# A change to a kernel

A Trainium2 kernel in raw Bass. Each change is traced through the code before it is run; then its result is given, and at the end why.

## The inputs

From the reference program:

~~~python
D_MODEL = 1024
BATCH = 1
SEQ = 256
DEPTH = 2
DEC_BATCH = 8
DEC_SEQ = 1
PAST_LEN = 2048
PAGE_SIZE = 128
S5_WIDTH = D_MODEL // 2
S5_GROUP = 16
S5_GROUPS = S5_WIDTH // S5_GROUP
S5_STATE = 64
GDN_HEAD_DIM = 128
GDN_WIDTH = D_MODEL // 2
GDN_HEADS = GDN_WIDTH // GDN_HEAD_DIM
GDN_CONV = 4
GDN_CHUNK = 64
QKV_WIDTH = 3 * GDN_WIDTH
D_FF = (7 * D_MODEL) // 2
N_EXPERTS = 8
TOP_K = 2
N_DENSE = (DEPTH + 1) // 2
N_MOE = DEPTH // 2
N_MOD = 6
NORM_EPS = 1e-6
L2_EPS = 1e-6
IN_SIZES = (S5_WIDTH, QKV_WIDTH, GDN_WIDTH, GDN_HEADS, GDN_HEADS, D_MODEL, D_MODEL)
IN_COLS = S5_WIDTH + QKV_WIDTH + GDN_WIDTH + 2 * GDN_HEADS + 2 * D_MODEL
kernel_name = 'hybrid_s5_gdn_adaln_moe_step'
~~~

The reference program's inputs, by name, type and shape:

~~~text
x_prompt: float32 [1, 256, 1024]
x_sample: float32 [8, 1, 1024]
c_prompt: float32 [1, 1024]
c_sample: float32 [8, 1024]
state_s5_re: float32 [2, 8, 32, 64]
state_s5_im: float32 [2, 8, 32, 64]
state_gdn: float32 [2, 8, 4, 128, 128]
state_conv: float32 [2, 8, 3, 1536]
g_mix: float32 [2, 1024]
g_ffn: float32 [2, 1024]
g_final: float32 [1024]
w_ada: float32 [2, 1024, 6144]
b_ada: float32 [2, 6144]
w_in: float32 [2, 1024, 4616]
s5_lambda_re: float32 [2, 32, 64]
s5_lambda_im: float32 [2, 32, 64]
s5_log_dt: float32 [2, 32]
s5_b_re: float32 [2, 32, 64, 16]
s5_b_im: float32 [2, 32, 64, 16]
s5_c_re: float32 [2, 32, 16, 64]
s5_c_im: float32 [2, 32, 16, 64]
s5_d: float32 [2, 512]
w_s5_glu: float32 [2, 512, 2048]
gdn_conv_w: float32 [2, 4, 1536]
gdn_a_log: float32 [2, 4]
gdn_dt_bias: float32 [2, 4]
gdn_norm_w: float32 [2, 128]
w_gdn_out: float32 [2, 512, 1024]
w_out: float32 [2, 1024, 1024]
w_ffn_gate_up: float32 [1, 1024, 7168]
w_ffn_down: float32 [1, 3584, 1024]
w_router: float32 [1, 1024, 8]
b_router: float32 [1, 8]
w_exp_gate_up: float32 [1, 8, 1024, 7168]
w_exp_down: float32 [1, 8, 3584, 1024]
~~~

## The kernel

This version passes the check below. Parts that the changes do not touch are left out, as marked.

~~~python
import math
from contextlib import ExitStack
import numpy as np
import concourse.bass as bass
from concourse import mybir
ALU = mybir.AluOpType
ACT = mybir.ActivationFunctionType
AX = mybir.AxisListType
F32 = mybir.dt.float32
F32R = mybir.dt.float32r
I32 = mybir.dt.int32
P = 128
D = 1024
SEQ = 256
NB = 8
N = SEQ + NB
KD = D // P
DEPTH = 2
S5W = D // 2
# ... lines 20 to 24 left out
QT = 3 * NH
TAPS = 4
HALF = SEQ // 2
NC = SEQ // HALF
FF = 7 * D // 2
FT = FF // P
NE = 8
CAP = 128
PASSES = -(-N // CAP)
# ... lines 34 to 37 left out
ADA_T = 6 * D // P
# ... lines 39 to 54 left out
CH = 512
# ... lines 56 to 58 left out
for _n, _w in (("g_mix", KD), ("g_ffn", KD), ("b_ada", ADA_T), ("s5_d", UT), ("conv_w", TAPS * QT), ("gdn_w", 1),
               ("lam_re", JT), ("lam_im", JT), ("log_dt", JT), ("a_log", NH), ("dt_bias", NH), ("g_final", KD),
               ("b_router", NE), ("quad", 4)):
# ... lines 62 to 66 left out
def trunk_program(nc, x_in, c_in, cols_in, masks_in, iota_in, sel_in, bpk_in, cpk_in, bt_in, s5s_in, gdn_in, conv_in,
                  wab_in, wr_in, w_in, y_out, s5_out, gdnp_out, gdns_out, conv_out):
    with ExitStack() as ctx:
        def sb(name, shape, dt=F32):
            return ctx.enter_context(nc.sbuf_tensor(name, shape, dt))
        sems = {}
        def sem(name):
            if name not in sems:
                sems[name] = ctx.enter_context(nc.semaphore(name))
            return sems[name]
        xT = sb("xT", [P, KD, N])
# ... lines 78 to 89 left out
        selw = sb("selw", [P, NE, NE])
        ones = sb("ones", [P, P])
        cT = sb("cT", [P, KD, 32])
        mods = sb("mods", [P, DEPTH, ADA_T, 1 + NB])
# ... lines 94 to 98 left out
        wr = sb("wr", [P, KD, NE])
# ... lines 100 to 102 left out
        tmp = sb("tmp", [P, 2, N])
        ssb = tmp[:, 1, :]
# ... lines 105 to 115 left out
        ini = sb("ini", [P, 4])
        rt = sb("rt", [P, 3, NE])
        rtx = sb("rtx", [P, 12, NE])
        pick = sb("pick", [P, 2, 3, NE + 2])
        cnt = sb("cnt", [1, 1], I32)
        ywt = sb("ywt", [P, 1])
        bank = [ctx.enter_context(nc.psum_tensor(f"bank{b}", [P, 512], F32)) for b in range(8)]
# ... lines 123 to 151 left out
        xsq = cv[:, 0:KD, :]
        mats = {}
        for i, names in enumerate(("decT vn", "dec y", "ln vb", "lnT", "att", "e", "eT", "p", "pT", "kbg nwT", "kg", "qg")):
# ... lines 155 to 163 left out
        sg = tmp
# ... lines 165 to 169 left out
        gsplit = [(over(f"ghi{i}", [P, SLOT * P], a, b), over(f"glo{i}", [P, SLOT * P], c, e))
                  for i, (a, b, c, e) in enumerate(pairs)]
        hth, htl = over("hth", [P, 3, D], slab_at, 0), over("htl", [P, 3, D], where(bpk), 0)
        acc = cv[:, 0:KD, :]
# ... lines 174 to 179 left out
        yh = over("yh", [P, D], arena_at, at_e + 4 * CH)
        yl = over("yl", [P, D], slab_at, QT * (3 + N) + KD * N + 4)
        dcT = over("dcT", [P, N], arena_at, at_e + 4 * CH + D)
        dsel = over("dsel", [P, 3, PAIR], arena_at, at_e + 4 * CH + D + N)
        dw = ar(at_e + 4 * CH + D + N + 3 * PAIR, 3, CAP)
        iota = ar(at_e + 4 * CH + D + N + 3 * PAIR + 3 * CAP, PASSES * CAP)
        def col(l, name, i=0, w=None):
            at, width = COLS[name]
            return cols[:, l, at + i:at + i + (width - i if w is None else w)]
# ... lines 189 to 192 left out
        def open_bank(pe, name, readers=1):
# ... lines 194 to 199 left out
            return bank[b]
        def filled(eng, name):
            b, n, _ = group[name]
            eng.wait_ge(full[b], n)
            return bank[b]
# ... lines 205 to 235 left out
        count = {}
        def then(eng, ins, name):
            count[name] = count.get(name, 0) + 1
            ins.then_inc(sem(name), 1)
            eng.wait_ge(sem(name), count[name])
        def takes(eng, ins, name):
            gives(ins, name)
            b, _, n = group[name]
            eng.wait_ge(free[b], n)
        LOADS = ("x", "c", "cols", "masks", "iota", "sel", "s5s", "conv0", "wab", "wr")
        for b in range(8):
            sem(f"full{b}")
        ld = {n: sem(f"in_{n}") for n in LOADS}
        block = ctx.enter_context(nc.Block())
        WARM = {("ffn", 0): 11, ("mix", 1): 7, ("ffn", 1): 12}
        TURN = 6
        LAG = SPL - 1
# ... lines 253 to 258 stand in the diff
            return b[:, :].rearrange("p (a b) -> p a b", b=PAIR)
        def rounds_of(eng, body):
# ... lines 261 to 267 stand in the diff
                with eng.Fori(1, PASSES) as a:
                    body.begin(a * (NE + 1), a * (NP + 1), a)
# ... lines 270 to 276 stand in the diff
        def turned_after(m):
            return [c for c in range(NCH) if m == KD * (c + 1) + TURN + SPL]
        Y_AFTER = [7, 11, 15]
        def out_at(l, i):
            return (MIX1_END if l else MIX0_END) - OUT_S + i
        def units(step):
            steps = list(UNITS)
            at = sum(UNITS[s] for s in steps[:steps.index(step)])
            return range(at, at + UNITS[step])
        def ada_ends(l):
            n = len(ADA_IN[l])
            return [2 * -(-ADA_S * (i + 1) // (2 * n)) - 1 for i in range(n)]
        def count_rms(tag):
            return {("mix", 0): 1, ("ffn", 0): 2, ("mix", 1): 3, ("ffn", 1): 4, ("end", 0): 5}[tag]
        @block.tensor
        def _(pe):
            def rms(tag):
                if tag == ("mix", 0):
                    pe.wait_ge(sem("ones_done"), 1)
                ps = open_bank(pe, ("rms",) + tag)
                for k in range(KD):
                    pe.wait_ge(sem("sq_done"), KD * (count_rms(tag) - 1) + k + 1)
                    ins = pe.matmul(ps[:, 0:N], ones[:, :], xsq[:, k, :], start=k == 0, stop=k == KD - 1)
# ... lines 300 to 302 left out
                if tag in WARM:
                    name = ("warm",) + tag
                    ps = open_bank(pe, name, 0)
                    for i in range(WARM[tag]):
                        ins = pe.matmul(ps[:, 0:N], ones[:, :], xT[:, i % KD, :], start=True, stop=True)
# ... lines 308 to 323 left out
            def bu(l, i):
                ps = [open_bank(pe, ("bu", l, 2 * i + h)) for h in range(2)]
                for slot in range(2):
                    if slot:
                        pe.wait_ge(sem("bu_half"), 2 * (UT * l + i + 1))
                    for c in range(2):
                        for odd, w in ((0, abk), (1, bpk)):
                            for h in range(2):
                                a = 32 * (2 * slot + h)
                                o = (2 * slot + c) * HALF
                                ins = pe.matmul(ps[h][:, o:o + HALF], w[a:a + 32, i, c, :],
                                                uT[a:a + 32, i, odd:SEQ:2], start=odd == 0, stop=odd == 1)
# ... lines 336 to 366 left out
            def ada_slots(n):
                for _ in range(n):
# ... lines 369 to 372 left out
                    for jj in range(2):
# ... lines 374 to 376 left out
                        ins = pe.matmul(bank[7][32 * j:32 * j + 32, :], cT[:, at // 2, :],
# ... lines 378 to 393 left out
            def mixer(l):
# ... lines 395 to 426 left out
                for j in range(1, S5_STEPS, 2):
# ... lines 428 to 434 left out
                    if j - 2 in ends:
                        ada_turn(*ADA_IN[l][ends.index(j - 2)])
                    if j in Y_AFTER:
                        s5_y(l, Y_AFTER.index(j))
# ... lines 439 to 462 left out
            def out_product(ps, i, b, xh, xl, first, last, begins, frees):
                hi, lo = gsplit[i % len(gsplit)]
                for n, (w, x) in enumerate(((hi, xh), (lo, xh), (hi, xl))):
# ... lines 466 to 508 left out
            def s5_y(l, i):
# ... lines 510 to 514 left out
                pe.matmul(ps[:, 0:SEQ:2], kbd[:, i, :], uT[:, i, 0:SEQ:2], start=True, stop=False)
                for c in range(2):
                    for jj in range(4):
                        j = 4 * i + jj
                        pe.matmul(ps[32 * jj:32 * jj + 32, 0:SEQ:2], cka[:, j, c, :], st[:, j % 8, c, 0:HALF],
                                  start=False, stop=c == 1)
                for c in range(2):
                    for jj in range(4):
                        j = 4 * i + jj
                        pe.matmul(ps[32 * jj:32 * jj + 32, 1:SEQ:2], ckk[:, j, c, :], st[:, j % 8, c, 1:1 + HALF],
                                  start=c == 0, stop=c == 1)
                for c in range(2):
                    for jj in range(4):
                        j = 4 * i + jj
                        ins = pe.matmul(ps[32 * jj:32 * jj + 32, SEQ:N], cpk[:, j, c, :], s5s[:, l, j, c, :],
# ... lines 530 to 540 left out
            def token_sums(name, squares, n):
                ps = open_bank(pe, name)
                for g in range(3):
                    m = P if g < 2 else NB
                    for i in range(n):
                        ins = pe.matmul(ps[0:m, n * g + i:n * g + i + 1], squares[:, i, P * g:P * g + m], ones[:, 0:1],
                                        start=True, stop=True)
                close(ins, name)
            def gdn(l, fill):
# ... lines 550 to 606 left out
                for s in range(3):
                    for c in range(NC):
                        taken(pe, ("p", l, c) if s == 0 else ("xT", l, s - 1, c))
                        pe.wait_ge(sem("lev_done"), NC * (3 * l + s) + c + 1)
                        batch4(("yl", l, s, c), one(at("eT", c), at("p", c)))
                    fill(f"yl{s}")
                    for c in range(NC):
                        taken(pe, ("yl", l, s, c))
                        if s < 2:
                            batch4(("x", l, s, c), one(at("pT", c), at("y", c)))
                        batch4(("xT", l, s, c), one(at("y", c), at("pT", c)))
                    fill(f"x{s}")
                for c in range(NC):
                    taken(pe, ("xT", l, 2, c))
# ... lines 621 to 649 left out
            def gdn_samples(l, fill):
# ... lines 651 to 658 left out
                close(pe.matmul(ps[:, 0:2 * hb], ones[0:NB, :], dg[:, :, :, :].rearrange("p a h b -> p (a h b)"),
                                start=True, stop=True), name)
                for h in range(NH):
# ... lines 662 to 666 left out
                    for b in range(NB):
                        i = h % 2 * NB + b
                        ins = pe.matmul(ps[:, 2 * i:2 * i + 2], s0[:, h * NB + b, :], cv[:, h:h + NH + 1:NH, SEQ + b],
# ... lines 670 to 674 left out
                close(pe.matmul(ps[:, 0:hb], ones[:, :], sx[:, 0, 0:hb], start=True, stop=True), name)
# ... lines 676 to 702 left out
            def split_product(o, part, xh, xl, first, last, begins):
                wh, wl = part(whi), part(wlo)
                for n, (w, x) in enumerate(((wh, xh), (wl, xh), (wh, xl))):
# ... lines 706 to 709 left out
            def dense():
                drained()
                BODY = 4 * RING
                with pe.Fori(0, UP_S // BODY) as it:
                    for s in range(BODY):
# ... lines 715 to 718 left out
                        for k in range(KD):
                            if s == 0:
                                pe.wait_ge(sem("hl_done"), k + 2)
                            ins = split_product(bank[2 * (f % 2) + half][:, 0:N],
# ... lines 723 to 726 left out
                for m in range(KD):
                    if m >= 2:
                        pe.wait_ge(sem("down_taken"), m - 1)
                    for k in range(FT):
# ... lines 731 to 736 left out
                        ins = split_product(bank[4 + m % 2][:, 0:N], lambda t: t[:, s % SPL, i * P:(i + 1) * P],
                                            ahi[:, k, :], alo[:, k, :], k == 0, k == FT - 1, i == 0)
                    ins.then_inc(sem("down_full"), 1)
                pe.wait_ge(sem("down_taken"), KD)
                stream.pos += FFN_S
            def experts_setup():
# ... lines 743 to 745 left out
                for k in range(KD):
                    pe.wait_ge(sem("h_act"), 2 * KD + k + 1)
                    for g in range(3):
                        m = P if g < 2 else NB
                        ins = pe.matmul(ps[g][0:m, 0:NE], hT[:, k, P * g:P * g + m], wr[:, k, :],
# ... lines 751 to 763 left out
                for g in range(4):
                    m = P if g != 2 else NB
                    o = ps[0:m, 8 * g:8 * g + 8]
                    for a in range(min(g, 3)):
                        ka = P if a < 2 else NB
                        ins = pe.matmul(o, ones[0:ka, 0:m], rt[0:ka, a, :], start=a == 0, stop=g == 3 and a == 2)
# ... lines 770 to 773 left out
            class Experts:
                def gather(self, i, pg, sets=2):
                    if i == 0:
                        pe.wait_ge(sem("dsel_done"), pg * 1 + 1)
                    if i >= sets:
                        pe.wait_ge(sem("gh_done"), pg * 4 + (i - sets + 1))
                        pe.wait_ge(sem("gl_done"), pg * 4 + (i - sets + 1))
                    for m in (2 * i, 2 * i + 1):
                        for part, src in enumerate((hth, htl)):
                            for t in range(3):
                                ins = pe.matmul(bank[2 * (i % sets) + part][:, PAIR * (m % 2):PAIR * (m % 2) + PAIR],
                                                src[:, t, m * P:(m + 1) * P], dsel[:, t, :], start=t == 0, stop=t == 2)
                    ins.then_inc(sem("gather_full"), 1)
                def combine(self, m, g):
                    if m == 0:
                        pe.wait_ge(sem("ye_done"), g * 2 + 2)
                    pe.wait_ge(sem("down_taken"), g * KD + (KD + m - 1))
                    pe.matmul(bank[4 + m % 2][:, 0:N], yh[:, m * P:(m + 1) * P], dcT[:, :], start=True, stop=False)
                    pe.matmul(bank[4 + m % 2][:, 0:N], yl[:, m * P:(m + 1) * P], dcT[:, :],
                              start=False, stop=True).then_inc(sem("down_full"), 1)
# ... lines 794 to 802 stand in the diff
                base = FFN_S
                if sub == 0:
                    pe.wait_ge(sem("gh_done"), pg * 4 + 4)
                    pe.wait_ge(sem("gl_done"), pg * 4 + 4)
                mine = slice(CAP * sub, CAP * sub + CAP)
                def turn(c):
                    pe.wait_ge(sem("act_done"), q * NCH + (FT + 1 + c + 1))
                    if c == 0:
                        pe.wait_ge(sem("dcT_done"), q * 1 + 1)
                    if c >= 2:
                        pe.wait_ge(sem("turned_done"), q * NCH + (c - 1))
                    for t in range(CH // P):
                        ins = pe.transpose(bank[4 + c % 2][:, CAP * t:CAP * t + CAP], erow[0:CAP, c % 2, t * P:(t + 1) * P],
                                           ident[0:CAP, 0:CAP])
                    ins.then_inc(sem("turned_full"), 1)
                for s in range(UP_S):
                    c, k = s // KD, s % KD
                    pe.wait_ge(sem("lo_done"), q * FFN_S + (base + s + 1))
# ... lines 821 to 823 left out
                    o = [bank[2 * (c % 2) + half][0:CAP, :] for half in range(2)]
                    for n, (x, part) in enumerate(((gh, 0), (gh, 1), (gl, 0))):
                        for half in range(2):
                            ins = pe.matmul(o[half], x[:, k, mine], w[part][:, CH * half:CH * half + CH],
# ... lines 828 to 836 left out
                    if s == DCT:
                        pe.wait_ge(sem("dw_done"), g * 3 + 3)
                        pe.wait_ge(sem("down_taken"), g * KD + 2 * KD - 1)
                        for t in range(3):
                            m = P if t < 2 else NB
                            ins = pe.transpose(bank[4][0:CAP, P * t:P * t + m], dw[0:m, t, :], ident[0:m, 0:m])
                        ins.then_inc(sem("dcT_full"), 1)
                for s in range(DOWN_S):
# ... lines 845 to 849 left out
                    for n, (x, part) in enumerate(((eh, 0), (eh, 1), (el, 0))):
                        for half in range(2):
                            ins = pe.matmul(bank[6 + half][0:CAP, :], x[:, s, :], w[part][:, CH * half:CH * half + CH],
                                            start=s == 0 and n == 0, stop=s == FT - 1 and n == 2)
                            if n == 0 and half == 0:
                                ins.then_inc(sem("spl_used"), 1)
                            if s == FT - 1 and n == 2:
                                ins.then_inc(sem("ye_full"), 1)
                    if s == TURN:
                        turn(NCH - 1)
                    if sub and UP_S + s in GATHER:
                        self.gather(GATHER.index(UP_S + s), pg + 1)
            mixer(0)
            rms(("ffn", 0))
            dense()
            mixer(1)
            rms(("ffn", 1))
            experts_setup()
            rounds_of(pe, Experts())
            for k in range(KD):
                pe.wait_ge(sem("sq_done"), KD * (count_rms(("end", 0)) - 1) + k + 1)
                ins = pe.matmul(bank[0][:, 0:N], ones[:, :], xsq[:, k, :], start=k == 0, stop=k == KD - 1)
            ins.then_inc(sem("end_full"), 1)
        @block.sync
        def _(sp):
            def segment(n0, n1, before, gone, each):
                def load(n, at=None):
                    sp.dma_start(ring[:, n % RING, :], w_in[n if at is None else at]).then_inc(landed[n % RING], 16)
                for n in range(n0, n0 + RING):
                    before(n - RING)
                    load(n)
                whole = (n1 - n0 - RING) // RING
                with sp.Fori(0, whole) as i:
                    for r in range(RING):
                        sp.wait_ge(sem(gone), i * RING + (each + r + 1))
                        load(n0 + RING + r, i * RING + (n0 + RING + r))
                for n in range(n0 + RING * (whole + 1), n1):
                    sp.wait_ge(sem(gone), each + n - n0 - RING + 1)
                    load(n)
            def mixer_slot(l, n0, n1):
                def wait(n):
                    if n == n1 - 1:
                        filled(sp, ("wo", l, KD - 1))
                    else:
                        sp.wait_ge(used, (MIX0_END - 1) * l + n - n0 + 1)
# ... lines 895 to 921 left out
            for e in range(1, NE):
# ... lines 923 to 925 left out
            with sp.If(most > CAP):
                with sp.Fori(1, PASSES) as a:
                    with sp.Fori(0, NE) as e:
                        expert_weights(a * NE + e, e, 0, FFN_S)
# ... lines 930 to 934 left out
        def _(act):
            act.dma_start(cT[:, :, :], c_in).then_inc(ld["c"], 16)
            act.dma_start(cols[:, :, :], cols_in).then_inc(ld["cols"], 16)
            act.dma_start(xT[:, :, :], x_in).then_inc(ld["x"], 16)
            act.dma_start(masks[:, :, :], masks_in).then_inc(ld["masks"], 16)
            act.wait_ge(sem("ones_done"), 1)
            act.activation(rstd[:, 0:1], ones[:, 0:1], ACT.Silu)
# ... lines 942 to 944 left out
            def squares(done=None, n=0):
                for k in range(KD):
                    if done:
                        act.wait_ge(sem(done), n + k + 1)
                    act.activation(xsq[:, k, :], xT[:, k, :], ACT.Square).then_inc(sem("sq_done"), 1)
            def root_next():
                act.activation(ini[:, 0:1], ones[:, 0:1], ACT.Sqrt)
# ... lines 952 to 954 left out
            def shift(l, at, n):
                for k in range(KD):
                    act.wait_ge(sem("h_scaled"), KD * ((0, 2, 3)[n]) + k + 1)
                    act.activation(hT[:, k, 0:SEQ], hT[:, k, 0:SEQ], ACT.Identity,
                                   bias=mods[:, l, at + k, 0:1]).then_inc(sem("h_act"), 1)
            def ada_copy(n):
# ... lines 961 to 963 left out
                act.activation(adas[:, :], bank[7][:, :], ACT.Copy).then_inc(sem("ada_copied"), 1)
            def unit(l, u):
# ... lines 966 to 968 left out
                else:
# ... lines 970 to 974 left out
                    gives(act.activation(tmp[:, m % 2, :], ps[:, 0:N], ACT.Sigmoid), name)
            def mixer(l):
# ... lines 977 to 980 left out
                squares("x_ffn" if l else None)
# ... lines 982 to 986 left out
                for m in range(UT + S5_STEPS):
# ... lines 988 to 998 left out
                    if UT <= m < UT + QT:
                        taken(act, name)
                        act.activation(cv[:, m - UT, 0:SEQ], raw[:, m - UT, 0:SEQ], ACT.Copy,
# ... lines 1002 to 1018 left out
                    if m >= UT and m - UT in ada_ends(l):
                        ada_copy(ADAS.index(ADA_IN[l][ada_ends(l).index(m - UT)]) + 1)
# ... lines 1021 to 1057 left out
                for s in range(3):
                    if s:
                        fill(f"x{s - 1}")
                    for c in range(NC):
                        name = ("yl", l, s, c)
                        ps = filled(act, name)
                        gives(act.activation(mats["y"][c], ps[:, :].rearrange("p (h t) -> p h t", h=NH), ACT.Copy), name)
                    fill(f"yl{s}")
# ... lines 1066 to 1084 left out
                ada_copy(ADAS.index(ADA_LATE[l]) + 1)
# ... lines 1086 to 1108 left out
            def outward(l):
# ... lines 1110 to 1113 left out
                for i, (k0, k1) in enumerate(((0, 1), (1, 3), (3, 5))):
# ... lines 1115 to 1133 left out
            act.activation(hh[:, :, SEQ:N], hT[:, :, SEQ:N], ACT.Copy).then_inc(sem("hh_done"), 1)
            for k in range(KD):
                act.wait_ge(sem("h_scaled"), KD + k + 1)
                act.activation(hh[:, k, 0:SEQ], hT[:, k, 0:SEQ], ACT.Identity,
                               bias=mods[:, 0, 24 + k, 0:1]).then_inc(sem("hh_done"), 1)
# ... lines 1139 to 1143 left out
            def dense_tile(it, f):
                act.wait_ge(sem("up_full"), it * (BODY // 2) + (f + 1))
                act.wait_ge(sem("act_done"), it * (BODY // 2) + (f + 1))
                act.activation(sg[:, f % 2, :], bank[2 * (f % 2)][:, 0:N], ACT.Silu).then_inc(sem("silu_done"), 1)
# ... lines 1148 to 1163 left out
            for k in range(KD):
                act.wait_ge(sem("x_mix"), KD + k + 1)
                act.activation(xsq[:, k, :], xT[:, k, :], ACT.Square).then_inc(sem("sq_done"), 1)
# ... lines 1167 to 1173 left out
            act.activation(ini[:, 1:2], ones[:, 0:1], ACT.Exp)
# ... lines 1175 to 1178 left out
                for half in range(2):
                    name = ("ht", g, half)
                    ps = filled(act, name)
                    gives(act.activation(hth[0:m, g, 512 * half:512 * half + 512], ps[0:m, :], ACT.Copy), name)
            act.wait_ge(sem("sel_done"), 1)
            act.activation(rtx[:, 6:9, :], rtx[:, 6:9, :], ACT.Exp).then_inc(sem("rexp_done"), 1)
            class Experts:
                def gathered(self, i, pg, sets=2):
                    act.wait_ge(sem("gather_full"), pg * 4 + (i + 1))
                    act.activation(gh[:, 2 * i:2 * i + 2, :], both(bank[2 * (i % sets)]),
                                   ACT.Copy).then_inc(sem("gh_done"), 1)
                def rows(self, g):
                    act.wait_ge(sem("ywt_done"), g + 1)
                    for half in range(2):
                        act.wait_ge(sem("ye_full"), g * 2 + (half + 1))
                        act.activation(yh[:, 512 * half:512 * half + 512], bank[6 + half][:, :], ACT.Copy,
                                       scale=ywt[:, 0:1]).then_inc(sem("yh_done"), 1)
# ... lines 1196 to 1203 stand in the diff
                for m in range(FFN_S):
                    n = MIX1_END + m
                    if not (a is None and e == 0 and m < LAG):
                        high(n % RING, q * (16 * FFN_S // RING) + 16 * (n // RING + 1), m, q * FFN_S + (FFN_S + m + 1))
                    for c in silu_after(m):
                        act.wait_ge(sem("up_full"), q * NCH + (FT + c + 1))
                        act.wait_ge(sem("act_done"), q * NCH + (FT + 1 + c - 1))
                        act.activation(srow[0:CAP, c % 2, :], bank[2 * (c % 2)][0:CAP, :],
                                       ACT.Silu).then_inc(sem("silu_done"), 1)
                    for c in turned_after(m):
                        act.wait_ge(sem("turned_full"), q * NCH + (c + 1))
                        act.activation(eh[:, 4 * c:4 * c + 4, :],
                                       bank[4 + c % 2][:, 0:4 * CAP].rearrange("p (a b) -> p a b", b=CAP),
                                       ACT.Copy).then_inc(sem("eh_done"), 1)
                    if m == ROWS:
                        self.rows(g)
                    if sub and m - LAG in GATHER:
                        self.gathered(GATHER.index(m - LAG), pg + 1)
            rounds_of(act, Experts())
            root_next()
            squares("x_ffn", KD)
            root(5)
        @block.vector
        def _(v):
            def d(ins):
                then(v, ins, "v")
            def bc(ap, shape):
                return ap.broadcast_to(shape)
            def mean_root(ps, n, width):
                return v.tensor_scalar(ssb[:, :], ps[:, 0:N], 1.0 / width, EPS, ALU.mult, ALU.add)
            state = {"norms": 0}
            def inverse_root(l, which):
# ... lines 1236 to 1239 left out
                takes(v, mean_root(ps, n, D), name)
                v.tensor_copy(ini[:, 3:4], ssb[:, 0:1]).then_inc(sem("ss_done"), 1)
                v.wait_ge(sem("root_done"), n + 1)
                d(v.reciprocal(rstd[:, :], rstd[:, :]))
            def norm(l, which, g, at, after=None):
                mod = mods[:, l]
# ... lines 1246 to 1249 left out
                hs = hT[:, :, SEQ:N]
                d(v.tensor_tensor(hs, xT[:, :, SEQ:N], bc(rstd[:, None, SEQ:N], [P, KD, NB]), ALU.mult))
                d(v.tensor_tensor(hs, hs, mod[:, at + 8:at + 16, 1:1 + NB], ALU.mult))
                v.tensor_tensor(hs, hs, mod[:, at:at + 8, 1:1 + NB], ALU.add).then_inc(sem("h_smp"), 1)
                for k in range(KD):
                    v.scalar_tensor_tensor(hT[:, k, 0:SEQ], xT[:, k, 0:SEQ], mod[:, at + 8 + k, 0:1], rstd[:, 0:SEQ],
# ... lines 1256 to 1262 left out
            def ts(o, a, s1, s2, op0, op1=ALU.bypass):
                if s2 is None:
# ... lines 1265 to 1283 left out
            def ada_mod(l, rd):
                name = ("adt", l, rd)
                ps = filled(v, name)[:, :].rearrange("p (t j x) -> p j t x", t=4, j=4)[:, :, :, 0:1 + NB]
                o = mods[:, l, 16 * rd:16 * rd + 16, :].rearrange("p (j t) b -> p j t b", t=4)
# ... lines 1288 to 1391 left out
            def s5_direct(l):
# ... lines 1393 to 1397 left out
                v.tensor_copy(ini[:, 3:4], kbd[:, 0, 0:1]).then_inc(sem("kbd_done"), 1)
            def s5_masked(l):
                for m in range(UT):
                    taken(v, ("in", l, m))
                v.tensor_tensor(mu.rearrange("p (u a b) -> p u a b", a=4, b=NB),
                                bc(uT[:, :, None, SEQ:N], [P, UT, 4, NB]),
# ... lines 1404 to 1461 left out
            def conv_tile(l, i):
                taken(v, ("in", l, UT + i))
                w = lambda t: col(l, "conv_w", QT * t + i, 1)
                o = cv[:, i, 0:SEQ]
                v.wait_ge(sem("tap_done"), QT * l + i + 1)
                for t in range(1, TAPS):
                    d(v.scalar_tensor_tensor(o, raw[:, i, t:t + SEQ], w(t), o, ALU.mult, ALU.add))
            def conv_samples(l):
                W = [P, QT, NB]
                wv = lambda t: bc(col(l, "conv_w", QT * t, QT)[:, :, None], W)
                o = cv[:, :, SEQ:N]
# ... lines 1473 to 1476 left out
                for t in range(1, TAPS):
                    src = conv0[:, l, :, :, t] if t < 3 else raw[:, :, 3 + SEQ:3 + N]
                    tt(e, src, wv(t), ALU.mult)
# ... lines 1480 to 1483 left out
                d(v.tensor_copy(cvo[:, :, 0, :], raw[:, :, SEQ:SEQ + 3]))
                d(v.tensor_copy(cvo[:, :, 1:1 + NB, 0:2], conv0[:, l, :, :, 1:3]))
                v.tensor_copy(cvo[:, :, 1:1 + NB, 2], raw[:, :, 3 + SEQ:3 + N]).then_inc(sem("cvo_done"), 1)
# ... lines 1487 to 1509 left out
            def qk_sums(l):
# ... lines 1511 to 1519 left out
                v.tensor_copy(ini[:, 3:4], qn[:, 0:1]).then_inc(sem("nrm_ss"), 1)
# ... lines 1521 to 1531 left out
            def samples_in(l):
                name = ("rs", l)
                ps = filled(v, name)[:, 0:2 * NH * NB].rearrange("p (h b) -> p h b", b=NB)
                x = cv[:, 0:2 * NH, SEQ:N]
# ... lines 1536 to 1540 left out
                q, k = (cv[:, NH * i:NH * i + NH, SEQ:N] for i in range(2))
# ... lines 1542 to 1545 left out
            def gdn(l, fill):
# ... lines 1547 to 1558 left out
                v.tensor_copy(ini[:, 3:4], gd[:, 8, 0:1]).then_inc(sem("gdx_done"), 1)
# ... lines 1560 to 1571 left out
                for c in range(NC):
# ... lines 1573 to 1579 left out
                    v.tensor_copy(ini[:, 3:4], mats["ln"][c][:, 0, 0:1]).then_inc(sem("ln_done"), 1)
# ... lines 1581 to 1615 left out
                for s in range(3):
# ... lines 1617 to 1619 left out
                    for c in range(NC):
                        filled(v, ("xT", l, s, c))
                        for n, m in (("p", "x"), ("pT", "xT"))[s == 2:]:
# ... lines 1623 to 1635 left out
            def gdn_samples(l, fill):
                hb = NH * NB
                vv = cv[:, 2 * NH:3 * NH, SEQ:N]
# ... lines 1639 to 1658 left out
                v.tensor_tensor(oT[:, :, SEQ:N], r(o), r(t), ALU.add).then_inc(sem("os_done"), 1)
# ... lines 1660 to 1665 left out
                v.tensor_copy(ini[:, 3:4], eg[:, 0:1]).then_inc(sem("vm_done"), 1)
# ... lines 1667 to 1681 left out
            def output_sums(l):
# ... lines 1683 to 1686 left out
                v.tensor_copy(ini[:, 3:4], qn[:, 0:1]).then_inc(sem("on_ss"), 1)
# ... lines 1688 to 1690 left out
            def gdn_output(l):
# ... lines 1692 to 1698 left out
                o = oT[:, :, SEQ:N]
                takes(v, v.tensor_tensor(o, o, ps, ALU.mult), name)
                v.tensor_copy(ini[:, 3:4], oT[:, 0, 0:1]).then_inc(sem("o_done"), 1)
            def unit(l, u):
# ... lines 1703 to 1709 left out
                v.tensor_tensor(ga, ga, tmp[:, m % 2, :], ALU.mult).then_inc(sem("glu_done"), 1)
            def mixer(l):
# ... lines 1712 to 1744 left out
                for j in range(S5_STEPS):
# ... lines 1746 to 1756 left out
                    if j % 2 and j - 2 in ends:
                        ada_mod(*ADA_IN[l][ends.index(j - 2)])
                    if j in Y_AFTER:
                        s5_output(l, Y_AFTER.index(j))
# ... lines 1761 to 1764 left out
                v.tensor_copy(ini[:, 3:4], s_pr[:, 0, 0:1]).then_inc(sem("sp_done"), 1)
# ... lines 1766 to 1779 left out
                for m in range(KD):
                    residual(lambda m: (filled(v, ("wo", l, m)), lambda ins: gives(ins, ("wo", l, m))), 16, "x_mix",
                             mods[:, l], [m])
# ... lines 1783 to 1786 left out
            def residual(src, at, done, mod, tiles=range(KD)):
                for m in tiles:
                    ps, mark = src(m)
                    e = tmp[:, 0, 0:NB]
                    d(v.tensor_tensor(e, ps[:, SEQ:N], mod[:, at + m, 1:1 + NB], ALU.mult))
                    d(v.tensor_tensor(xT[:, m, SEQ:N], xT[:, m, SEQ:N], e, ALU.add))
                    ins = v.scalar_tensor_tensor(xT[:, m, 0:SEQ], ps[:, 0:SEQ], mod[:, at + m, 0:1], xT[:, m, 0:SEQ],
                                                 ALU.mult, ALU.add)
                    mark(ins)
                    v.tensor_copy(ini[:, 3:4], mod[:, at + m, 0:1]).then_inc(sem(done), 1)
            def s5_output(l, i):
# ... lines 1798 to 1801 left out
                v.tensor_copy(ini[:, 3:4], uT[:, i, 0:1]).then_inc(sem("y_sum"), 1)
            def route():
# ... lines 1804 to 1806 left out
                for g in range(3):
                    m = P if g < 2 else NB
                    name = ("rl", g)
                    takes(v, v.tensor_tensor(lg[0:m, g], filled(v, name)[0:m, 0:NE], br[0:m], ALU.add), name)
                v.wait_ge(ld["sel"], 16)
                W = [P, 3, NE, NE]
                before, same = ar(at_e, 3, NE, NE), ar(at_e + CH, 3, NE, NE)
# ... lines 1814 to 1821 left out
                v.tensor_tensor(rtx[:, 6:9, :], lg, bc(rtx[:, 9, 0:3, None], [P, 3, NE]),
# ... lines 1823 to 1832 left out
                ps = filled(v, name)[:, 0:32].rearrange("p (g e) -> p g e", e=NE)
# ... lines 1834 to 1839 left out
                v.tensor_copy(pick[:, 0, :, 0:NE], pos).then_inc(sem("cnt_done"), 1)
                v.wait_ge(ld["iota"], 16)
                v.wait_ge(sem("cnt_done"), 1)
            def route_weights():
# ... lines 1844 to 1848 left out
                tt(cw, cw, bc(rtx[:, 9, 0:3, None], [P, 3, NE]), ALU.mult)
                d(v.tensor_copy(pick[:, 1, :, 0:NE], cw))
            class Experts:
                def columns(self, m, a):
                    return iota[0:m, 0:CAP] if a is None else iota[0:m, bass.ds(a * CAP, CAP)]
# ... lines 1854 to 1860 left out
                    for t in range(3):
                        m = P if t < 2 else NB
                        for s in range(2):
                            p1 = pick[0:m, 0, t, bass.ds(e + s, 1)]
                            ins = v.tensor_scalar(dsel[0:m, t, CAP * s:CAP * s + CAP], self.columns(m, a), p1, None,
                                                  ALU.is_equal)
                    ins.then_inc(sem("dsel_done"), 1)
                def gathered(self, i, pg, sets=2):
                    v.wait_ge(sem("gather_full"), pg * 4 + (i + 1))
                    v.tensor_copy(gl[:, 2 * i:2 * i + 2, :], both(bank[2 * (i % sets) + 1])).then_inc(sem("gl_done"), 1)
                def rows(self, g):
                    for half in range(2):
                        i = slice(512 * half, 512 * half + 512)
                        v.wait_ge(sem("yh_done"), g * 2 + (half + 1))
                        v.scalar_tensor_tensor(yl[:, i], bank[6 + half][:, :], ywt[:, 0:1], yh[:, i].bitcast(F32),
                                               ALU.mult, ALU.subtract).then_inc(sem("ye_done"), 1)
                def add(self, m, g):
                    v.wait_ge(sem("down_full"), g * KD + (KD + m + 1))
# ... lines 1879 to 1884 stand in the diff
                    v.memset(ywt[:, :], 0.0).then_inc(sem("ywt_done"), 1)
                    for half in range(2):
                        v.memset(bank[6 + half][0:CAP, :], 0.0).then_inc(sem("ye_full"), 1)
# ... lines 1888 to 1898 stand in the diff
            def expert(self, q, g, pg, e, sub, a):
                for m in range(FFN_S):
                    if not (a is None and e == 0 and m < LAG):
                        low(m, q * FFN_S + (FFN_S + m + 1))
                    for c in silu_after(m):
                        v.wait_ge(sem("silu_done"), q * NCH + (FT + c + 1))
                        v.tensor_tensor(erow[0:CAP, c % 2, :], srow[0:CAP, c % 2, :], bank[2 * (c % 2) + 1][0:CAP, :],
                                        ALU.mult).then_inc(sem("act_done"), 1)
                    for c in turned_after(m):
                        v.wait_ge(sem("eh_done"), q * NCH + (c + 1))
                        i = slice(4 * c, 4 * c + 4)
                        v.tensor_tensor(el[:, i, :], four(bank[4 + c % 2]), eh[:, i, :].bitcast(F32),
                                        ALU.subtract).then_inc(sem("turned_done"), 1)
                    if m == ROWS + 1:
                        self.rows(g)
                    if m == DCT + LAG:
                        v.wait_ge(sem("dcT_full"), q * 1 + 1)
                        v.tensor_reduce(ywt[:, 0:1], bank[4][:, 0:N], AX.X, ALU.max).then_inc(sem("ywt_done"), 1)
# ... lines 1917 to 1922 stand in the diff
                            self.choose(e + 1, a)
                    if sub and m - LAG in GATHER:
                        self.gathered(GATHER.index(m - LAG), pg + 1)
            v.memset(ones[:, :], 1.0).then_inc(sem("ones_done"), 1)
            v.wait_ge(ld["masks"], 16)
            mixer(0)
            def low(m, count):
                v.wait_ge(sem("hi_done"), count)
                v.tensor_tensor(wlo[:, m % SPL, :], ring[:, (low.base + m) % RING, :], whi[:, m % SPL, :].bitcast(F32),
                                ALU.subtract).then_inc(sem("lo_done"), 1)
            low.base = MIX0_END
            def hidden_low(k):
                v.wait_ge(sem("hh_done"), k + 2)
                v.wait_ge(sem("h_scaled"), KD + k + 1)
                v.scalar_tensor_tensor(hl[:, k, 0:SEQ], hT[:, k, 0:SEQ], mods[:, 0, 24 + k, 0:1],
                                       hh[:, k, 0:SEQ].bitcast(F32), ALU.add, ALU.subtract).then_inc(sem("hl_done"), 1)
            def hidden(k):
                if k == 0:
                    v.wait_ge(sem("hh_done"), 1)
                    v.tensor_tensor(hl[:, :, SEQ:N], hT[:, :, SEQ:N], hh[:, :, SEQ:N].bitcast(F32),
# ... lines 1943 to 1945 left out
            v.tensor_copy(ini[:, 2:3], rstd[:, 0:1]).then_inc(sem("act_done"), 1)
# ... lines 1947 to 1952 left out
            def dense_tile(it, f):
                v.wait_ge(sem("silu_done"), it * (BODY // 2) + (f + 1))
                v.tensor_tensor(sg[:, f % 2, :], sg[:, f % 2, :], bank[2 * (f % 2) + 1][:, 0:N],
# ... lines 1956 to 1966 left out
            def down(m):
                v.wait_ge(sem("down_full"), m + 1)
                return bank[4 + m % 2], lambda ins: ins.then_inc(sem("down_taken"), 1)
            done = 0
            for s in range(UP_S + LAG, FFN_S):
# ... lines 1972 to 1975 left out
                    s5_decay(1)
                if s == UP_S + 12:
                    s5_angle(1)
                if s == UP_S + 15:
                    s5_rotation(1)
                if s == UP_S + 18:
                    s5_factor(1)
                if s == UP_S + 21:
                    s5_gain(1)
                if s == UP_S + 24:
                    s5_gain_imag(1)
                while done < KD and (FT * (done + 1) - 1) // SLOT + SPL <= s - UP_S:
                    residual(down, 40, "x_ffn", mods[:, 0], [done])
                    done += 1
            residual(down, 40, "x_ffn", mods[:, 0], range(done, KD))
            low.base = MIX1_END
            mixer(1)
# ... lines 1993 to 2001 stand in the diff
            v.wait_ge(sem("root_done"), 5)
            d(v.reciprocal(rstd[:, :], rstd[:, :]))
            for k in range(KD):
                v.scalar_tensor_tensor(hT[:, k, :], xT[:, k, :], col(0, "g_final", k, 1), rstd[:, :],
                                       ALU.mult, ALU.mult).then_inc(sem("y_done"), 1)
        @block.gpsimd
        def _(pool):
            def p(ins):
                then(pool, ins, "p")
            def tables(l):
                pool.wait_ge(sem("rot_done"), l + 1)
                cd, sd, t1, t2 = (pw[:, i, :] for i in range(4))
                p(pool.tensor_copy(cd, sm[:, 5, :]))
                p(pool.tensor_copy(sd, sm[:, 6, :]))
                def double():
                    p(pool.tensor_tensor(t1, cd, cd, ALU.mult))
                    p(pool.tensor_tensor(t2, sd, sd, ALU.mult))
                    p(pool.tensor_tensor(sd, sd, cd, ALU.mult))
                    p(pool.tensor_tensor(cd, t1, t2, ALU.subtract))
# ... lines 2021 to 2039 left out
            def layer(l):
                if l:
                    pool.wait_ge(sem("x_ffn"), KD)
# ... lines 2043 to 2063 left out
                for h in range(NH):
                    filled(pool, ("skq", l, h // 2))
                    part, eg = s0[:, NB * h:NB * h + NB, :], rowb[:, 0, NB * h:NB * h + NB, None]
                    pool.tensor_tensor(part, part, eg.broadcast_to([P, NB, P]), ALU.mult).then_inc(sem("s0_dec"), 1)
# ... lines 2068 to 2085 left out
            p(pool.memset(dcT[:, :].bitcast(F32), 0.0))
            p(pool.memset(dsel[:, 2, :].bitcast(F32), 0.0))
            pool.memset(acc, 0.0).then_inc(sem("pad_done"), 1)
# ... lines 2089 to 2105 left out
def _const():
# ... lines 2107 to 2115 left out
    iota = np.broadcast_to(np.arange(PASSES * CAP, dtype=np.float32), (P, PASSES * CAP)).copy()
    sel = np.broadcast_to((np.arange(NE)[None, :] < np.arange(NE)[:, None]).astype(np.float32), (P, NE, NE)).copy()
    return masks, iota, sel
def layouts(i):
# ... lines 2120 to 2139 left out
    for part, (bn, cn) in enumerate((("s5_b_re", "s5_c_re"), ("s5_b_im", "s5_c_im"))):
        b = i[bn].reshape(DEPTH, UT, 4, 2, ST, C5)
        cc = i[cn].reshape(DEPTH, JT, 2, C5, ST)
        for g in range(2):
            bpk[:, :, :, g, :, part, g, :] = b[:, :, :, g].transpose(0, 1, 2, 4, 3)
            cpk[:, g, :, :, part, g, :] = cc[:, :, g].transpose(0, 3, 1, 2)
            bt[:, g, :, :, part, g, :] = i[bn].reshape(DEPTH, JT, 2, ST, C5)[:, :, g].transpose(0, 2, 1, 3)
# ... lines 2147 to 2153 left out
    wr = i["w_router"][0].reshape(KD, P, NE).transpose(1, 0, 2)
# ... lines 2155 to 2176 left out
    for e in range(NE):
        parts += [i["w_exp_gate_up"][0, e].reshape(KD, P, 2, NCH, CH).transpose(3, 0, 1, 2, 4).reshape(UP_S, P, 2 * CH),
                  i["w_exp_down"][0, e].reshape(DOWN_S, P, D)]
# ... lines 2180 to 2185 left out
def kernel(**inputs):
# ... lines 2187 to 2198 left out
    y = r["out_y"].transpose(2, 1, 0).reshape(N, D)
# ... lines 2200 to 2203 left out
    out = (y[None, :SEQ], y[SEQ:, None], s5[:, 0, :1], s5[:, 1, :1], gp, cv[:, :1], s5[:, 0, 1:], s5[:, 1, 1:], gs,
           cv[:, 1:])
    return tuple(np.ascontiguousarray(a) for a in out)
~~~

## The check

Each version is built for the chip and then run in the instruction-level simulator with its race detector on. The run must end, and the outputs must be finite and agree with the reference within bounds. A version can fail by a data race, a semaphore race, a deadlock, NaN or inf, wrong values, a read of memory that it has not written, or a refusal by the build. The simulator fills memory that was never written with NaN and refuses most reads of bytes that still belong to an earlier tile.

## Change 1, to the kernel above

~~~diff
--- before.py
+++ after.py
@@ -253,6 +253,7 @@
         ROWS = 2
         COMBINE = range(3, 11)
         DCT = 11
+        EARLY = range(24, 24 + 4 * KD, 4)
         GATHER = range(UP_S + 6, UP_S + 14, 2)
         NP = NE // 2
         def both(b):
@@ -261,7 +262,7 @@
             body.begin(0, 0, None)
             for e in range(NE):
                 body(e, e, e // 2, e, e % 2, None)
-            body.end(NE)
+            body.finish(NE)
             eng.wait_ge(sem("cnt_done"), 1)
             most = eng.value_load(cnt[0:1, 0:1])
             with eng.If(most > CAP):
@@ -270,7 +271,8 @@
                     with eng.Fori(0, NP) as i:
                         for s in range(2):
                             body(a * NE + i * 2 + s, a * (NE + 1) + i * 2 + s, a * (NP + 1) + i, i * 2 + s, s, a)
-                    body.end(a * (NE + 1) + NE)
+                    body.end(a * (NE + 1) + NE, a)
+                body.spilled()
         ADAS = [(0, 0)] + ADA_IN[0] + [ADA_LATE[0]] + ADA_IN[1] + [ADA_LATE[1]]
         def silu_after(m):
             return [c for c in range(NCH) if m == KD * (c + 1) + SPL - 1]
@@ -794,9 +796,26 @@
                 def begin(self, g, pg, a):
                     for i in range(4):
                         self.gather(i, pg, 3 if a is None else 2)
-                def end(self, g):
+                def end(self, g, a):
                     for m in range(KD):
                         self.combine(m, g)
+                def finish(self, g):
+                    for t, (n0, n1) in enumerate(((SEQ, N), (0, SEQ))):
+                        for m in range(KD):
+                            if t == 0 and m % 4 == 0:
+                                pe.wait_ge(sem("ye_done"), g * 2 + m // 4 + 1)
+                            if t:
+                                o = bank[m // 2][:, SEQ * (m % 2):SEQ * (m % 2) + SEQ]
+                            else:
+                                o = bank[4][:, NB * m:NB * m + NB]
+                            for i, part in enumerate((yh, yl)):
+                                ins = pe.matmul(o, part[:, m * P:(m + 1) * P], dcT[:, n0:n1], start=i == 0, stop=i == 1)
+                            if t:
+                                ins.then_inc(sem("down_full"), 1)
+                        if t == 0:
+                            ins.then_inc(sem("smp_full"), 1)
+                def spilled(self):
+                    pass
                 def __call__(self, q, g, pg, e, sub, a):
                     expert(self, q, g, pg, sub)
             def expert(self, q, g, pg, sub):
@@ -1196,8 +1215,12 @@
                 def begin(self, g, pg, a):
                     for i in range(4):
                         self.gathered(i, pg, 3 if a is None else 2)
-                def end(self, g):
+                def end(self, g, a):
                     self.rows(g)
+                def finish(self, g):
+                    self.rows(g)
+                def spilled(self):
+                    act.wait_ge(sem("x_spill"), (KD + 2) * (PASSES - 1))
                 def __call__(self, q, g, pg, e, sub, a):
                     expert(self, q, g, pg, e, sub, a)
             def expert(self, q, g, pg, e, sub, a):
@@ -1879,6 +1902,9 @@
                     v.tensor_tensor(acc[:, m, :], acc[:, m, :], bank[4 + m % 2][:, 0:N],
                                     ALU.add).then_inc(sem("down_taken"), 1)
                 def begin(self, g, pg, a):
+                    if a is not None:
+                        v.memset(acc, 0.0).then_inc(sem("acc_zero"), 1)
+                        v.wait_ge(sem("acc_zero"), a)
                     self.choose(0, a)
                     for i in range(4):
                         self.gathered(i, pg, 3 if a is None else 2)
@@ -1888,11 +1914,43 @@
                     if a is None:
                         route_weights()
                     self.weigh(0, a)
-                def end(self, g):
+                def end(self, g, a):
                     self.rows(g)
                     for m in range(KD):
                         self.add(m, g)
                     v.wait_ge(sem("down_taken"), g * KD + 2 * KD)
+                    xs, e, gate = self.samples()
+                    v.tensor_tensor(e, acc[:, :, SEQ:N], gate, ALU.mult).then_inc(sem("x_spill"), 1)
+                    v.wait_ge(sem("x_spill"), a * (KD + 2) - (KD + 1))
+                    v.tensor_tensor(xs, xs, e, ALU.add).then_inc(sem("x_spill"), 1)
+                    for k in range(KD):
+                        self.onto(k, acc[:, k, 0:SEQ]).then_inc(sem("x_spill"), 1)
+                    v.wait_ge(sem("x_spill"), a * (KD + 2))
+                def samples(self):
+                    e = tmp[:, 0, 0:KD * NB].rearrange("p (k b) -> p k b", b=NB)
+                    return xT[:, :, SEQ:N], e, mods[:, 1, 40:40 + KD, 1:1 + NB]
+                def onto(self, k, src):
+                    return v.scalar_tensor_tensor(xT[:, k, 0:SEQ], src, mods[:, 1, 40 + k, 0:1], xT[:, k, 0:SEQ],
+                                                  ALU.mult, ALU.add)
+                def early(self, k):
+                    if k == 0:
+                        xs, e, gate = self.samples()
+                        d(v.tensor_tensor(e, acc[:, :, SEQ:N], gate, ALU.mult))
+                        d(v.tensor_tensor(xs, xs, e, ALU.add))
+                    d(self.onto(k, acc[:, k, 0:SEQ]))
+                def finish(self, g):
+                    self.rows(g)
+                    xs, e, gate = self.samples()
+                    v.wait_ge(sem("smp_full"), 1)
+                    d(v.tensor_tensor(e, bank[4][:, 0:KD * NB].rearrange("p (k b) -> p k b", b=NB), gate, ALU.mult))
+                    d(v.tensor_tensor(xs, xs, e, ALU.add))
+                    for k in range(KD):
+                        v.wait_ge(sem("down_full"), g * KD + (KD + k + 1))
+                        self.onto(k, bank[k // 2][:, SEQ * (k % 2):SEQ * (k % 2) + SEQ]).then_inc(sem("x_ffn"), 1)
+                    v.wait_ge(sem("x_ffn"), 2 * KD)
+                    v.tensor_copy(ini[:, 3:4], e[:, 0, 0:1]).then_inc(sem("down_taken"), KD)
+                def spilled(self):
+                    pass
                 def __call__(self, q, g, pg, e, sub, a):
                     expert(self, q, g, pg, e, sub, a)
             four = lambda b: b[:, 0:4 * CAP].rearrange("p (a b) -> p a b", b=CAP)
@@ -1917,6 +1975,8 @@
                         v.tensor_scalar(dcT[:, :], bank[4][:, 0:N], 0.0, None, ALU.is_gt).then_inc(sem("dcT_done"), 1)
                     if m - LAG in COMBINE:
                         self.add(m - LAG - COMBINE[0], g)
+                    if a is None and e == NE - 1 and m in EARLY:
+                        self.early(EARLY.index(m))
                     if m == UP_S:
                         self.weigh(e + 1, a)
                         if sub:
@@ -1993,9 +2053,6 @@
             norm(1, "ffn", "g_ffn", 24)
             route()
             rounds_of(v, Experts())
-            def summed(m):
-                return acc[:, m, :], lambda ins: None
-            residual(summed, 40, "x_ffn", mods[:, 1])
             v.wait_ge(sem("end_full"), 1)
             d(mean_root(bank[0], 4, D))
             v.tensor_copy(ini[:, 3:4], ssb[:, 0:1]).then_inc(sem("ss_done"), 1)
~~~

### Trace

1. Hunks in order.
   - `EARLY = range(24, 24 + 4 * KD, 4)`: eight steps, 24 to 52.
   - `rounds_of`: the main round ends in `finish(NE)`, spill passes end in `end(..., a)`, then `spilled()`.
   - PE `finish`: samples into `bank[4][:, 0:64]`, prompt tokens into `bank[0..3]`, two tiles per bank; `ye_done`, `smp_full`, `down_full`.
   - ACT: `finish` runs `rows`; `spilled` waits `x_spill`.
   - DVE: `begin` zeroes `acc` (`acc_zero`); `end` adds `acc` onto `xT` (`x_spill`); `samples`, `onto`, `early` and `finish` are new (`x_ffn`, and `down_taken` by KD).
   - DVE `expert` calls `early`; the closing `residual(summed, ...)` is removed.

2. Counts in `finish`, g = 8. `rows(0..7)` give `ye_done` 16 and `rows(8)` takes it to 17 and 18. PE waits 17 at m = 0 and 18 at m = 4. Tiles 0..3 read columns 0:512 of `yh` and `yl`, which are half 0, so the wait matches. `dcT` was last written in expert 7, and `turn(0)` waited `dcT_done` at 8 before this. The operands are ready.

3. Do earlier readers still hold banks 0..4? Expert 7 has sub = 1, so it still runs `gather` and `gathered` for pg 4 on banks 0..3. ACT's copies come before ACT's `rows(8)`, whose `yh_done` DVE awaits before `ye_done`. DVE's own reads precede its `rows(8)`. ACT and DVE queues are strict FIFO. Bank 4's `turn(6)` result was read by both before `rows(8)` too. The first writes in `finish` are therefore guarded.

4. Does `early` see a complete `acc`? `add(7, 7)` runs at m = 10 + LAG, and `early(0)` at m = 24. Between them DVE increments `lo_done`, PE waits on `lo_done`, fills a chunk (`up_full`), ACT answers with `silu_done`, and DVE waits on it in `silu_after`. With KD = 8 and `LAG = SPL - 1`, chunk 1 lands at m = 16 + LAG. The value of SPL is in a left-out line; a small ring lag puts that before 24. For the `xT` updates, `d` waits after each one. Nothing printed reads `xT` meanwhile.

5. `down_taken`: dense gives 8, experts 0..7 give 64, and `finish` adds 8, so 80. A spill pass with g = 9 needs 72 + 8 + m - 1 = 79 at m = 0, which is met. The single increment of 8 sits on a compute instruction. The Trainium skill's overview says compute semaphores step by 1, but no printed line shows a build check that refuses 8. It remains a small open risk.

6. Operand legality. `onto` takes one tensor from PSUM plus SBUF tensors. The sample product takes `bank[4]` and the SBUF gate, and `e` is 64 columns of `tmp[:, 0, :]`, which has 264. Each DVE instruction has at most one PSUM tensor input.

7. Accumulation bits: each tile's pair (start, stop) completes before the next start in the same bank. Clearing bits keeps data, so tile m = 0 survives tile m = 1. Values are sound.

8. Two tiles per bank, with a signal per tile. m = 0 writes `bank[0][:, 0:256]` and increments `down_full` to 73. DVE, after `smp_full`, waits `g * KD + (KD + k + 1)` = 73 and reads `bank[0][:, 0:256]`. PE meanwhile may write m = 1 into `bank[0][:, 256:512]`. Nothing orders that write with the read. The skill's page "PSUM — Partial Sum Buffer" says TensorE writing and VectorE reading one bank and quadrant at once is a collision even on disjoint columns. The wait in `bu`, `if slot: pe.wait_ge(sem("bu_half"), ...)`, only holds back the second half of a bank behind PE's own writes of the first half; no DVE read is in that pair. `finish` has no wait that orders PE's write of tile m = 1 with DVE's read. PE could be ahead in time, so the actual overlap depends on speed.

9. Is there also an overlap in bytes? After the rounds, PE runs
   `pe.wait_ge(sem("sq_done"), KD * (count_rms(("end", 0)) - 1) + k + 1)` and
   `pe.matmul(bank[0][:, 0:N], ones[:, :], xsq[:, k, :], ...)`.
   For k = 0 it needs `sq_done` 33. ACT produces that from `squares("x_ffn", KD)`, which waits `x_ffn` at 9 for k = 0. `finish` raises `x_ffn` to 9 on `onto(0)`, the read of `bank[0][:, 0:256]`. `onto(1)` then reads `bank[0][:, 256:512]` and raises it to 10.

10. So PE's first closing matmul writes `bank[0]` columns 0:264 once `onto(0)` is complete. It shares columns 256:264 with `onto(1)`, and the whole bank besides. Could another wait order it? After `finish` PE waits only on `cnt_done`, long since raised, loads `cnt`, and skips the If. `x_ffn` at 16 is awaited by DVE alone: `v.wait_ge(sem("x_ffn"), 2 * KD)`. ACT's path from `x_ffn` 9 to `sq_done` 33 does not touch `onto(1)`. The pair is unordered.

11. In the former code the final residual read `acc` in SBUF, so bank 0 had no DVE reader when PE wrote it. Moving the source to PSUM created the reader, and the start of the closing norm has no wait for it. A late `onto(1)` would also feed wrong columns into tile 1.

12. Remaining places. In the spill branch, `acc_zero` reaches a at pass a. `x_spill` steps 10 per pass: the first wait is 10a - 9, the last 10a, and ACT's wait is (KD + 2)(PASSES - 1) = 20 with PASSES = 3. These agree. `acc` shares bytes with `xsq`; ACT's square 0 follows `onto(0)`, after the last DVE read of `acc` on a no-spill run. No deadlock shows.

13. Weighing: the unordered pair on `bank[0]`, DVE's `onto(1)` against PE's closing matmul k = 0, overlaps in bytes and lacks an ordering wait on every schedule. The `finish` pair (write m = 1 against read k = 0) is met earlier and is of the same kind. The increment by 8 is only a possible build matter. The forecast is a data race reported on PSUM bank 0.

Verdict before the run: it fails with a data race (chance of passing: 5 in 100).

### Result

The version failed with a data race.

~~~text
PsumBankConflict: PSUM bank conflict (core 0): DVE READ(bank0) and the earlier PE WRITE(bank0) both use PSUM bank 0, partitions 0-31, and nothing orders them: the earlier instruction is PE instruction #9501 and engine DVE is only synchronized with PE instructions through #9499.
Prior Instruction I-10967 :  PE Matmult out=[dt.float32@bank0_set+256:[[512, 128], [1, 256]]] in=[dt.float32r@dcT_79_set:[[264, 128], [1, 256]], dt.float32r@yl_78_set+128:[[1024, 128], [1, 128]]] start_tensor_calc=False stop_tensor_calc=True tile_size=(128, 128) tile_position=(0, 0)  update:S[down_full]++1
Current Instruction I-24821 : DVE TensorScalarPtr wait:S[down_full]>=73 out=[dt.float32@xT_set:[[2112, 128], [1, 256]]] in=[dt.float32@bank0_set:[[512, 128], [1, 256]], dt.float32@mods_set+792:[[864, 128], [1, 1]], dt.float32@xT_set:[[2112, 128], [1, 256]]] op0=AluOpType.mult reverse0=False op1=AluOpType.add reverse1=False apply_transpose=False is_tensor_scalar_addr=False is_scalar_tensor_tensor=True is_tensor_tensor_scan=False negate_second_output=False  update:S[x_ffn]++1
~~~

## Trying a fix

Step 8 found this: `down_full` >= 73 covers PE #9499, tile 0; #9501 is the bank0+256 write for tile 1. DVE must await both tiles of a bank. Steps 9 and 10 found the sibling: PE's closing write must await `onto(1)`. Both waits keep the layout.

~~~diff
--- before.py
+++ after.py
@@ -886,4 +886,5 @@
             experts_setup()
             rounds_of(pe, Experts())
+            pe.wait_ge(sem("x_ffn"), KD + 2)
             for k in range(KD):
                 pe.wait_ge(sem("sq_done"), KD * (count_rms(("end", 0)) - 1) + k + 1)
@@ -1946,5 +1947,5 @@
                     d(v.tensor_tensor(xs, xs, e, ALU.add))
                     for k in range(KD):
-                        v.wait_ge(sem("down_full"), g * KD + (KD + k + 1))
+                        v.wait_ge(sem("down_full"), g * KD + (KD + 2 * (k // 2) + 2))
                         self.onto(k, bank[k // 2][:, SEQ * (k % 2):SEQ * (k % 2) + SEQ]).then_inc(sem("x_ffn"), 1)
                     v.wait_ge(sem("x_ffn"), 2 * KD)
~~~

DVE now waits for 74, 76, 78 and 80, each reached once both tiles of a bank are written. PE's wait for `x_ffn` at 10 puts its closing write after `onto(1)`. PE has issued every `finish` product by then, so no cycle forms. Later increments come in order from one engine, so neither wait races. Totals stay unchanged. What remains is a fault in left-out lines, or one in the spill branch that the first stop hid. Chance of passing: 88 in 100.

The patched version passed the check.

The run confirms that both waits together pass; neither was tried alone, so the need for the wait on `x_ffn` rests on steps 9 and 10, and the patched version was not run on a chip. The patch cures the fault by real ordering. It keeps two tiles per bank and gives up the overlap of an even tile's `onto` with the next tile's products. No printed line shows another place to mend.

## Why change 1 failed

The deciding rule, given by the message and by the PSUM page of the Trainium skill, is that TensorE and VectorE need an order per bank and 32-partition quadrant, even at disjoint columns.

Before the change, `combine` alternated between banks 4 and 5 and waited on `down_taken` before it reused one. The last residual read `acc` in SBUF, so bank 0 had no late reader.

A chip would be exposed too: that page reports `PSUM_COLLISION` and wrong read data when a TensorE write and a VectorE read overlap in time. Whether they overlap in this kernel is not run.

The trace in hindsight. The forecast was right. Step 8 decided it, with the exact pair. Step 13 led with the other pair but correctly called the `finish` pair "met earlier". One sentence of step 10 is false: DVE is not alone in waiting for `x_ffn` at 16, since ACT's `squares("x_ffn", KD)` waits for it at k = 7. That wait stands before `sq_done` 40, not 33, so it does not hold back PE's first closing matmul, and the pair of step 10 is still unordered.

That second pair, `onto(1)` against the closing matmul, is not in the message. The patched version orders it with PE's wait for `x_ffn` at `KD + 2`, and it was not run without that wait. The result shows that the build did not refuse the increment of `down_taken` by KD, step 5's doubt. Step 4 rests on the left-out value of SPL; the patched version keeps `EARLY` unchanged and passes. The spill counts of step 12 recount correctly, but whether a run took that branch is not shown.

To carry over. When a change makes VectorE read matmul tiles directly from PSUM with one signal per tile, check what else TensorE may write in that bank and quadrant before the read completes, including the next tile at other columns and the next phase's matmul.
